# A change to a kernel

A Trainium2 kernel in raw Bass for eight cores. Each change is traced through the code before it is run; then its result is given, and at the end why.

## The inputs

From the reference program:

~~~python
D_MODEL = 2048
BATCH = 4
SEQ = 2048
DEPTH = 1
DEC_BATCH = 128
DEC_SEQ = 8
CHUNK = 128
A_WIDTH = 1024
A_GROUPS = 4
A_GROUP_DIM = A_WIDTH // A_GROUPS
B_WIDTH = 1024
CONV_W = 3
N_MEM = 256
X_HEADS = 4
X_HEAD_DIM = D_MODEL // X_HEADS
D_FF = 4 * D_MODEL
EPS = 1e-6
IN_WIDTHS = (A_WIDTH, A_WIDTH, B_WIDTH, B_WIDTH, B_WIDTH, D_MODEL, D_MODEL)
IN_WIDTH = sum(IN_WIDTHS)
IN_SPLITS = tuple(int(s) for s in np.cumsum(IN_WIDTHS)[:-1])
def setup_inputs(seed: int = 0) -> dict:
    key = jax.random.key(seed)
    ks = jax.random.split(key, 32)
    f32 = jnp.float32
    def nrm(k, shape, scale=1.0):
        return jax.random.normal(k, shape, f32) * scale
    def gain(k, shape):
        return 1.0 + 0.1 * jax.random.normal(k, shape, f32)
    return {
        "x_prompt": nrm(ks[0], (BATCH, SEQ, D_MODEL)),
        "x_sample": nrm(ks[1], (DEC_BATCH, DEC_SEQ, D_MODEL)),
        "state_conv": nrm(ks[2], (DEPTH, DEC_BATCH, CONV_W - 1, B_WIDTH)),
        "cache_mem_k": nrm(ks[3], (DEPTH, DEC_BATCH, N_MEM, X_HEADS, X_HEAD_DIM)),
        "cache_mem_v": nrm(ks[4], (DEPTH, DEC_BATCH, N_MEM, X_HEADS, X_HEAD_DIM)),
        "mem_prompt": nrm(ks[5], (BATCH, N_MEM, D_MODEL)),
        "norm_mix_g": gain(ks[6], (DEPTH, D_MODEL)),
        "w_in": nrm(ks[7], (DEPTH, D_MODEL, IN_WIDTH), D_MODEL ** -0.5),
        "ln_v_g": gain(ks[8], (DEPTH, A_WIDTH)),
        "ln_v_b": nrm(ks[9], (DEPTH, A_WIDTH), 0.02),
        "w_spatial": nrm(ks[10], (DEPTH, A_GROUPS, CHUNK, CHUNK), CHUNK ** -0.5),
        "b_spatial": gain(ks[11], (DEPTH, A_GROUPS, CHUNK)),
        "conv_w": nrm(ks[12], (DEPTH, CONV_W, B_WIDTH), CONV_W ** -0.5),
        "w_branch_a": nrm(ks[13], (DEPTH, A_WIDTH, D_MODEL), A_WIDTH ** -0.5),
        "w_branch_b": nrm(ks[14], (DEPTH, B_WIDTH, D_MODEL), B_WIDTH ** -0.5),
        "w_mix_out": nrm(ks[15], (DEPTH, D_MODEL, D_MODEL), D_MODEL ** -0.5),
        "norm_x_g": gain(ks[16], (DEPTH, D_MODEL)),
        "norm_mem_g": gain(ks[17], (DEPTH, D_MODEL)),
        "w_q": nrm(ks[18], (DEPTH, D_MODEL, D_MODEL), D_MODEL ** -0.5),
        "w_k": nrm(ks[19], (DEPTH, D_MODEL, D_MODEL), D_MODEL ** -0.5),
        "w_v": nrm(ks[20], (DEPTH, D_MODEL, D_MODEL), D_MODEL ** -0.5),
        "w_x_out": nrm(ks[21], (DEPTH, D_MODEL, D_MODEL), D_MODEL ** -0.5),
        "norm_mlp_g": gain(ks[22], (DEPTH, D_MODEL)),
        "w_up": nrm(ks[23], (DEPTH, D_MODEL, D_FF), D_MODEL ** -0.5),
        "w_down": nrm(ks[24], (DEPTH, D_FF, D_MODEL), D_FF ** -0.5),
        "norm_final_g": gain(ks[25], (D_MODEL,)),
    }
~~~

## The kernel

This version passes the check below. Parts that the changes do not touch are left out, as marked.

~~~python
import numpy as np
from contextlib import ExitStack
import concourse.bass as bass
import concourse.mybir as mybir
from concourse.bass_utils import run_bass_kernel_spmd
F32 = mybir.dt.float32
BF16 = mybir.dt.bfloat16
AF = mybir.ActivationFunctionType
ALU = mybir.AluOpType
AX = mybir.AxisListType
NCORES = 8
P = 128
D = 2048
KC = 16
NPR = 1024
NSM = 128
TO = NPR + NSM
TX = TO + 2
NT = 3
NW = TO // NT
AW = 1024
EPS = 1e-6
OFF_U, OFF_V, OFF_B, OFF_C, OFF_XIN, OFF_GA, OFF_GB = 0, 1024, 2048, 3072, 4096, 5120, 7168
SCALE = 512 ** -0.5
NB = 3
NKV = 7
SLAB = 4096
BLK = 1024
TH = TO // 2
TQ = TH // 2
PRODS = (2, 5, 1, 4, 3, 7, 6)
V_AFTER = {"cx1": 0, "bu0": 1, "bu1": 2, "bu2": 3, "bu3": 4, "bu4": 5, "bu5": 6, "bu6": 7}
CXBU = ["cx0", "cx1"] + [n for c in range(6) for n in ("bu%d" % c, "cx%d" % (c + 2))] + ["bu6", "bu7"]
def pe_order():
    o = [("x", k) for k in range(KC)]
    for s in range(3):
        for ti in range(9):
            if s or ti >= 7:
                o.append(("v", s, ti))
            if (s, ti) == (1, 3):
                o += [("rb", 0, 0), ("rb", 0, 1)]
            if (s, ti) == (1, 5):
                o.append(("rb", 0, 2))
            if s == 2 and ti < 4:
                o.append(("ms", ti))
            if (s, ti) == (2, 7):
                o.append(("mb",))
    for n in CXBU:
        c = int(n[2])
        o += [("C", c), ("I", c)] if n[:2] == "cx" else [("B", c), ("Z", c), ("U", c)]
        if n in V_AFTER:
            o += [("V", V_AFTER[n], 0), ("V", V_AFTER[n], 1)]
    for jj in range(8):
        j = 2 * jj
        o += [("GA", j), ("GA", j + 1), ("GB", j), ("GB", j + 1), ("K", j), ("K", j + 1)]
        o += [("BA", j), ("BB", j), ("BA", j + 1), ("BB", j + 1)]
    for k in range(KC):
        o.append(("mix", k))
        if k:
            o.append(("st", 1, k - 1))
    o += [("qs",), ("st", 1, 15), ("qse",)]
    for c in range(4):
        o.append(("q", 0, c))
        o += [("k", 0, b) for b in range((0, 7, 10, 13)[c], (7, 10, 13, 16)[c])]
    o += [("sp", 0, p) for p in range(4)]
    for h in range(1, 4):
        n_vv = (0, 2, 2, 2, 2, 2, 3, 3) if h > 1 else (0, 0, 0, 4, 3, 3, 3, 3)
        o.append(("ss", h - 1))
        for i in range(8):
            o.append(("q" if i % 2 else "qa", h, i // 2))
            if i == 0:
                o.append(("ts", h - 1))
            if h == 1 and i in (1, 2):
                o.append(("tp", 0, i - 1))
            o += [("vv", h - 1, b) for b in range(sum(n_vv[:i]), sum(n_vv[:i + 1]))]
        o += [("pv", h - 1, 0), ("pv", h - 1, 1), ("sp", h, 0), ("pv", h - 1, 2), ("pv", h - 1, 3)]
        for k in range(KC):
            o += [("xo", h - 1, k), ("k", h, k)]
            if k in (3, 6, 9):
                o.append(("sp", h, k // 3))
            if k in (13, 15):
                o.append(("tp", h, (k - 13) // 2))
    o += [("ss", 3)] + [("pv", 3, c) for c in range(4)]
    for k in range(KC):
        o.append(("xp", k))
        if k == 0:
            o.append(("ts", 3))
        if k >= 2:
            o.append(("st", 2, k - 2))
        if k >= 1:
            o.append(("vv", 3, k - 1))
    o.append(("vv", 3, 15))
    o += [("xs", 0), ("xs", 1), ("st", 2, 14), ("st", 2, 15), ("sts", 2), ("up", 0, 0), ("rb", 2, 0), ("rb", 2, 1),
          ("rb", 2, 2), ("up", 0, 1)]
    o += [("up", 0, j) for j in range(2, KC)]
    for fg in range(4):
        if fg:
            o += [("up", fg, j) for j in range(KC)]
        for m in range(8):
            for i in PRODS:
                if i == 6 and fg == 3 and m:
                    o.append(("st3", m - 1))
                o.append(("dm", fg, m, i))
    o += [("st3", 7), ("rbf",)]
    return o
def act_order():
    o = [("sq", 0, k) for k in range(KC)] + [("rs", 0)]
    for s in range(3):
        for ti in range(9):
            o += [("vc", s, ti), ("vs", s, ti)]
            if (s, ti) == (1, 3):
                o += [("rbc", 0, 0), ("rbc", 0, 1)]
            if (s, ti) == (1, 5):
                o.append(("rbc", 0, 2))
            if (s, ti) in ((1, 5), (1, 7), (2, 1), (2, 3)):
                o.append(("msq", {(1, 5): 0, (1, 7): 1, (2, 1): 2, (2, 3): 3}[s, ti]))
            if (s, ti) == (2, 4):
                o.append(("mrs",))
    o += [("mbc",), ("lnsq",)] + [("vn", ti) for ti in range(9)]
    for c in range(8):
        o += [(n, c) for n in ("cs", "t0", "t0s", "pl", "pss")]
        if c:
            o += [("Vb", c - 1, 0), ("Vo", c - 1), ("Vb", c - 1, 1)]
    o += [("Vb", 7, 0), ("Vo", 7), ("Vb", 7, 1)]
    for jj in range(8):
        j = 2 * jj
        o += [("sg", j, 0), ("sg", j + 1, 0), ("sg", j, 1), ("sg", j + 1, 1)]
    for k in range(KC):
        o += [("sq", 1, k), ("xn", 1, k)]
    o.append(("rs", 1))
    o += [("stc", 0)] + [("ex", 0, t) for t in range(8)]
    for h in range(1, 4):
        o += [("sex", h - 1), ("tsc", h - 1)]
        if h == 1:
            o += [("tpc", 0, 0), ("tpc", 0, 1)]
        o += [("osc", h - 1), ("pvc", h - 1, 0), ("pvc", h - 1, 2)]
        o += [("ex", h, t) for t in range(8)] + [("tpc", h, 0), ("stc", h), ("tpc", h, 1)]
    o += [("sex", 3), ("pvc", 3, 0), ("pvc", 3, 2), ("tsc", 3)]
    for k in range(KC):
        o.append(("sq", 2, k))
        if k % 2:
            o.append(("xn", 2, k))
    o += [("osc", 3), ("sqs", 2), ("rs", 2)] + [("rbc", 2, t) for t in range(3)]
    for fg in range(4):
        o += [("us", fg, j) for j in range(KC)]
    o += [("sq", 3, k) for k in range(KC)] + [("rs", 3)]
    return o
def dve_order():
    o = [("c", i) for i in range(4)] + [("X", k) for k in range(KC)]
    o += [("rc", 0), ("dg", 0), ("dgh",), ("c", 4), ("c", 5), ("rr",)]
    o += [("mn", q) for q in range(4)] + [("mrc",), ("mdg",)]
    o += [("ln", i) for i in range(9)]
    def tiles(*ts):
        return [(n, t) for t in ts for n in (("lg", "lb") if t < 8 else ("lg", "lf", "lb"))]
    def cx(c):
        return [("t1", c), ("t1h", c)], [(n, c) for n in ("p01", "p2", "ps", "ph", "a1", "a1s", "a2", "a2s", "cr")]
    for n in CXBU:
        c = int(n[2])
        if n[:2] == "cx":
            a, b = cx(c)
            if c == 0:
                o += tiles(0, 1) + a + tiles(2, 3) + b + tiles(4)
            elif c == 1:
                o += a + tiles(5, 6) + b + tiles(7, 8)
            else:
                o += a + b
        else:
            o += [(m, c) for m in ("yb", "z01", "z2", "zr", "zs", "zrs", "ya")]
    for jj in range(8):
        j = 2 * jj
        o += [("g", j, 0), ("g", j + 1, 0), ("g", j, 1), ("g", j + 1, 1)]
        o += [("Kb", j), ("Ko", j), ("Kb", j + 1), ("Ko", j + 1)]
        o += [("ma", j), ("mc", j), ("mm", j), ("ma", j + 1), ("mc", j + 1), ("mm", j + 1)]
    o += [("r1", k) for k in range(KC)] + [("rc", 1)]
    o += [("qs",)] + [("q", 0, c) for c in range(4)]
    for p in range(4):
        o += [("mx", 0, p), ("nm", 0, p)]
    for h in range(1, 4):
        o += [("smx", h - 1), ("snm", h - 1)]
        if h == 1:
            o.append(("ri", 0))
        o += [("sri", h - 1), ("spn", h - 1)]
        if h == 1:
            o.append(("pn", 0))
        o += [("q", h, c) for c in range(4)]
        o += [("pvc", h - 1, 1), ("mx", h, 0), ("nm", h, 0), ("pvc", h - 1, 3)]
        for k in range(KC):
            o.append(("xo", h - 1, k))
            if k in (3, 6, 9):
                o += [("mx", h, k // 3), ("nm", h, k // 3)]
            if k == 11:
                o += [("ri", h), ("pn", h)]
    o += [("smx", 3), ("snm", 3), ("sri", 3), ("spn", 3), ("pvc", 3, 1), ("pvc", 3, 3)]
    for k in range(KC):
        o.append(("xp", k))
        if k % 2 == 0:
            o.append(("xn", 2, k))
    o += [("xsa", 0), ("xsa", 1), ("xns",), ("rc", 2), ("dg", 2)]
    for fg in range(4):
        for c in range(8):
            if c == 7:
                o += [("wp", fg, 0), ("w1", fg, 0)]
            o.append(("ur", fg, 2 * c))
            if c:
                o += [(n, fg, c - 1) for n in ("h1", "h2", "h3", "h4")]
            o.append(("ur", fg, 2 * c + 1))
        o += [(n, fg, 7) for n in ("h1", "h2", "h3", "h4")]
        for m in range(8):
            o += [(n, fg, m) for n in ("w3", "w4", "d2", "d5", "d1", "d4", "d3")]
            if m < 7:
                o += [("wp", fg, m + 1), ("w1", fg, m + 1)]
            o += [("d7", fg, m), ("d6", fg, m)]
            if fg == 3 and m:
                o.append(("ss", m - 1))
    o += [("ss", 7), ("rc", 3), ("dg", 3)] + [("y", k) for k in range(KC)]
    return o
def slab_order():
    o = [(("v", s), "w_vx", s, ("v", max(s - 1, 0), 8)) for s in range(4)]
    for n in CXBU:
        c = int(n[2])
        if n[:2] == "cx":
            o.append((("cx", c), "w_cx", c, ("I", c)))
        else:
            o.append((("bu", c), "w_bu", c, ("U", c)))
        if n in V_AFTER:
            s = V_AFTER[n]
            o.append((("V", s), "w_v", s, ("V", s, 1)))
    for jj in range(8):
        o += [(("GA", jj), "w_ga", jj, ("GA", 2 * jj + 1)), (("GB", jj), "w_gb", jj, ("GB", 2 * jj + 1)),
              (("K", jj), "w_k", jj, ("K", 2 * jj + 1)), (("AB", jj), "w_ab", jj, ("BB", 2 * jj + 1))]
    o += [(("mix", s), "w_mix", s, ("mix", 2 * s + 1)) for s in range(8)]
    o += [(("q", 0, i), "w_q", i, ("q", 0, 2 * i + 1)) for i in range(2)]
    for h in range(1, 4):
        o += [(("q", h, i), "w_q", 2 * h + i, ("q", h, 2 * i + 1)) for i in range(2)]
        o += [(("xo", h - 1, i), "w_xo", 2 * (h - 1) + i, ("xo", h - 1, 8 * i + 7)) for i in range(2)]
    o += [(("xo", 3, i), "w_xo", 6 + i, ("xs", 1)) for i in range(2)]
    for fg in range(4):
        o += [(("up", fg, i), "w_up", 8 * fg + i, ("up", fg, 2 * i + 1)) for i in range(8)]
        o += [(("down", fg, i), "w_down", 8 * fg + i, ("dm", fg, i, 6)) for i in range(8)]
    return o
def set_units():
    o = []
    for u in pe_order():
        n = u[0]
        if n == "C":
            o.append((u, "dve", ("t1h", u[1])))
        elif n == "I":
            o.append((u, "dve", ("ph", u[1])))
        elif n == "B":
            o.append((u, "dve", ("yb", u[1])))
        elif n == "U":
            o.append((u, "dve", ("ya", u[1])))
        elif n in ("GA", "GB"):
            o.append((u, "dve", ("g", u[1], 0 if n == "GA" else 1)))
        elif n in ("BA", "BB"):
            o.append((u, "dve", ("ma" if n == "BA" else "mc", u[1])))
        elif n == "mix":
            o.append((u, "dve", ("r1", u[1])))
        elif n == "qa" or (n == "q" and u[1] == 0):
            o.append((("q", u[1], u[2]), "dve", ("q", u[1], u[2])))
        elif n == "sp" and u[1] == 0 and u[2] != 2:
            o.append((u, "act", ("ex", 0, 2 * u[2] + 1)))
        elif n == "pv":
# ... lines 264 to 271 left out
def build_program():
    nc = bass.Bass("TRN2", target_bir_lowering=False)
    def din(name, shape):
        return nc.dram_tensor(name, list(shape), F32, kind="ExternalInput").ap()
    def dout(name, shape):
        return nc.dram_tensor(name, list(shape), F32, kind="ExternalOutput").ap()
# ... lines 278 to 282 left out
    W = {n: din(n, [cnt, P, SLAB]) for n, cnt in (
        ("w_vx", 4), ("w_cx", 8), ("w_bu", 8), ("w_ga", 8), ("w_gb", 8), ("w_ab", 8), ("w_k", 8), ("w_v", 8),
        ("w_mix", 8), ("w_q", 8), ("w_xo", 8), ("w_up", 32), ("w_down", 32))}
    gains = din("gains", [P, 5, KC])
# ... lines 287 to 296 left out
    convs_o = dout("convs", [P, 8, 16, 2])
    chunkv_o = dout("chunkv", [NSM, AW])
    PE = {n: i + 1 for i, n in enumerate(pe_order())}
    ACT = {n: i + 1 for i, n in enumerate(act_order())}
    DVE = {n: i + 1 for i, n in enumerate(dve_order())}
# ... lines 302 to 306 left out
    def slab_in(i):
        return 16 * sum(slab_slot[j] == slab_slot[i] for j in range(2, i + 1))
    def slab_before(i):
        return max(j for j in range(i) if slab_slot[j] == slab_slot[i])
    def v_number(s, ti):
        return ti - 7 if s == 0 else 2 + 9 * (s - 1) + ti
    def v_bank_reader(n):
        if n < 6:
            return ("vs", 0, n)
        m = n - 6
        return ("vs", 0, 7 + m) if m < 2 else ("vs", 1 + (m - 2) // 9, (m - 2) % 9)
# ... lines 318 to 325 left out
    with es:
        def sb(name, shape, dt=F32):
            return es.enter_context(nc.sbuf_tensor(name, list(shape), dt))
        def pst(name, shape, dt=F32):
            return es.enter_context(nc.psum_tensor(name, list(shape), dt))
        BIG = sb("BIG", [P, 16 * TX // 2 + 16 * TO // 2])
        X = BIG[:, 0:8 * TX].bitcast(BF16).rearrange("p (k t) -> p k t", k=KC)
        Y = BIG[:, 8 * TX:8 * TX + 8 * TO].bitcast(BF16).rearrange("p (k t) -> p k t", k=KC)
        R = BIG[:, 0:16 * TO].rearrange("p (k t) -> p k t", k=KC)
        Mr = sb("M", [P, 8 * TO])
        vraw = Mr[:, :].rearrange("p (i n) -> p i n", i=9)
        Mb = Mr[:, :].bitcast(BF16)
        M = Mb.rearrange("p (k t) -> p k t", k=KC)
        H = M
        Q = Mb[:, 0:4 * TO].rearrange("p (c t) -> p c t", c=4)
        O = Mb[:, 4 * TO:8 * TO].rearrange("p (c t) -> p c t", c=4)
        pn = Mb[:, 8 * TO:8 * TO + 2048].rearrange("p (t m) -> p t m", t=8)
        expf = Mr[:, 5632:7680].rearrange("p (t m) -> p t m", t=8)
        PT = Mb[:, 15360:15360 + 2 * TO].rearrange("p (a t) -> p a t", a=2)
# ... lines 345 to 356 left out
        G = Zr[:, 3204:3204 + 4 * TO].rearrange("p (q t) -> p q t", q=4)
        UW = sb("UW", [P, 4096 + 2308 + 1536 + 256])
        Ur = UW[:, 0:4096]
        mst = Ur[:, :].rearrange("p (k m) -> p k m", k=KC)
        KT = Ur[:, 0:2048].bitcast(BF16).rearrange("p (k m) -> p k m", k=KC)
        Vb = Ur[:, 2048:4096].bitcast(BF16).rearrange("p (a d) -> p a d", a=2)
        HS = UW[:, 0:12 * TH].bitcast(BF16).rearrange("p (c q t) -> p c q t", c=8, q=3)
        tu = UW[:, 12 * TH:12 * TH + TO]
        sqsm = Ur[:, 2 * TO:2 * TO + 1024].bitcast(BF16).rearrange("p (k t) -> p k t", k=KC)
        wbuf = sb("wbuf", [P, NB, SLAB], BF16)
        S = UW[:, 4096:6404]
# ... lines 368 to 378 left out
        CA = UW[:, 6404:7940]
# ... lines 380 to 409 left out
        PS = pst("PS", [P, 8, 512])
# ... lines 411 to 416 left out
        def sem(name):
            return es.enter_context(nc.semaphore(name))
        pe_unit, act_op, dve_op = sem("pe_unit"), sem("act_op"), sem("dve_op")
# ... lines 420 to 425 left out
        xr_in = [sem("xr_in%d" % k) for k in range(KC)]
        kst_out = sem("kst_out")
        chunkv_out, conv_out, y_out = sem("chunkv_out"), sem("conv_out"), sem("y_out")
        block = es.enter_context(nc.Block())
        def t3(ap):
            return ap.rearrange("p (a t) -> p a t", a=NT)
        def q2(ap):
            return ap.rearrange("p (a t) -> p a t", a=2)
        def twice(ap):
            return ap.unsqueeze(1).to_broadcast([P, 2, 2, TQ])
        def h_of(j):
            return j // 2 + 8 * (j % 2)
        def vb_of(s, ti):
            return vbank[ti] if s == 0 and ti < 7 else vbank[v_number(s, ti) % 6]
        def v_cols(s):
            return slice(0, 512) if s == 0 else slice(256 + 256 * s, 512 + 256 * s)
        def acc_of(u):
            return acc[set_at[u] % 2]
        def sp_bank(h, p):
            return mb[1][:, :] if h or p == 2 else acc_of(("sp", h, p))[:, 0, :]
        @block.sync
        def _(e):
            e.dma_start(out=gn[:, :, :], in_=gains[:, :, :]).then_inc(gn_in, 16)
            for k in range(KC):
                if k == 3:
                    e.dma_start(out=ident_f[:, :], in_=ident[:, :]).then_inc(ident_in, 16)
                if k >= 3:
                    e.wait_ge(act_op, ACT["sq", 0, k - 3])
                    e.wait_ge(dve_op, DVE["X", k - 3])
                e.dma_start(out=xs[k % 3], in_=xT[k, :, :]).then_inc(xs_in[k % 3], 16)
            e.dma_start(out=mst, in_=mem[:, :, :]).then_inc(mem_in, 16)
            for dst, src in ((cw[:, :, :], cwt[:, :, :]), (sconvT, sconv[:, :, :]),
                             (bspb.rearrange("p g t -> p (g t)").unsqueeze(1), bsp[0:1, :].partition_broadcast(P))):
                e.dma_start(out=dst, in_=src).then_inc(const_in, 16)
            e.dma_start(out=lng.unsqueeze(1), in_=lnv[0:1, :].partition_broadcast(P)).then_inc(lnv_in, 16)
            e.dma_start(out=lnb.unsqueeze(1), in_=lnv[1:2, :].partition_broadcast(P)).then_inc(lnv_in, 16)
            e.wait_ge(dve_op, DVE["lf", 8])
            e.dma_start(out=chunkv_o[:, :], in_=vraw[:, 8, :]).then_inc(chunkv_out, 16)
            for s in range(8):
                e.wait_ge(act_op, ACT["Vo", s])
                e.dma_start(out=mv_o[:, s * 256:(s + 1) * 256], in_=kst).then_inc(kst_out, 16)
            e.wait_ge(act_op, ACT["pss", 7])
            e.dma_start(out=convp_o[:, :, :], in_=pl[:, :, :]).then_inc(conv_out, 16)
            e.dma_start(out=convs_o[:, :, :, :], in_=pss).then_inc(conv_out, 16)
            for m in range(8):
                e.wait_ge(dve_op, DVE["Ko", 2 * m + 1])
                e.dma_start(out=mk_o[:, 2 * m:2 * m + 2, :],
                            in_=kst.rearrange("p (a n) -> p a n", a=2)).then_inc(kst_out, 16)
            e.wait_ge(pe_unit, PE["GB", 15])
            for k in range(8):
                e.dma_start(out=R[:, k, :], in_=xT[k, :, 0:TO]).then_inc(xr_in[k], 16)
            e.wait_ge(pe_unit, PE["BB", 15])
            for k in range(8, KC):
                e.dma_start(out=R[:, k, :], in_=xT[k, :, 0:TO]).then_inc(xr_in[k], 16)
            for k in range(KC):
                e.wait_ge(dve_op, DVE["y", k])
                e.dma_start(out=y_o[k, :, :], in_=R[:, k, :]).then_inc(y_out, 16)
            e.wait_ge(y_out, 16 * KC)
            e.wait_ge(conv_out, 32)
            e.wait_ge(chunkv_out, 16)
            e.wait_ge(kst_out, 16 * 16)
        @block.gpsimd
        def _(e):
            for i in range(4):
                if i >= 2:
                    e.wait_ge(dve_op, DVE["X", 3 * i - 5])
                e.dma_start(out=wbuf[:, i // 2, (i % 2) * 2048:(i % 2) * 2048 + 2048],
                            in_=W["w_vx"][i // 2, :, (i % 2) * 2048:(i % 2) * 2048 + 2048]).then_inc(v_in[i], 16)
            e.wait_ge(dve_op, DVE["X", 8])
            loads = []
            for i, (name, w, row, last) in enumerate(slabs):
                if i < 2:
                    continue
                need = PE[slabs[slab_before(i)][3]] if i >= NB else 0
                loads.append((need, i, "w", i))
            for i, u in enumerate(kv_units):
                need = PE[kv_units[i - NKV]] if i >= NKV else PE["mix", 0]
                loads.append((need, PE[u], u[0], i))
# ... lines 504 to 519 left out
        def _(e):
            def slab(name, nk=KC):
                i = slab_at[name]
                e.wait_ge(w_in[slab_slot[i]], slab_in(i))
                return wbuf[:, slab_slot[i], :].rearrange("p (k n) -> p k n", k=nk)
            def take_set(u):
                n = set_at[u]
                if n >= 2:
                    _, eng, op = sets[n - 2]
                    if eng == "act":
                        e.wait_ge(act_op, ACT[op])
                    else:
                        e.wait_ge(dve_op, DVE[op])
                else:
                    e.wait_ge(act_op, ACT["vs", 2, 8])
                return acc[n % 2]
            def linear(a, wb, col, src, k0=0, ks=range(KC), nk=KC, halo=False):
                for k in ks:
                    for t in range(NT):
                        w = NW + 2 if halo and t == NT - 1 else NW
                        m = e.matmul(a[:, t, 0:w], lhsT=wb[:, k0 + k, col:col + P],
                                     rhs=src[:, k0 + k, t * NW:t * NW + w], start=(k == 0), stop=(k == nk - 1))
                return m
            def stat(bank, k, tiles):
                for t in range(tiles):
                    c0 = t * P if t < 9 else TX - P
                    m = e.matmul(bank[:, t:t + 1], lhsT=sqr[:, k % 2, c0:c0 + P], rhs=ones_b[:, 0:1],
                                 start=(k == 0 and t == 0), stop=(k == KC - 1), skip_group_check=True)
                return m
            for u in pe_order():
# ... lines 550 to 563 left out
                    n = 256 if s else 512
                    if s:
                        wb = slab(("v", s + 1))
                    e.wait_ge(act_op, ACT[v_bank_reader(v_number(s, ti))])
                    for k in range(KC):
                        m = e.matmul(vb_of(s, ti)[:, 0:n], lhsT=X[:, k, ti * P:(ti + 1) * P], rhs=wb[:, k, :],
                                     start=(k == 0), stop=(k == KC - 1))
                    m.then_inc(pe_unit, 1)
                elif kind == "rb":
                    n, t = u[1], u[2]
                    if t == 0:
                        e.wait_ge(dve_op, DVE["dgh",] if n == 0 else DVE["dg", n])
                    if t == 2:
                        e.wait_ge(act_op, ACT["rbc", n, 0])
                    if n == 0 and t == 0:
                        e.wait_ge(act_op, ACT["vs", 0, 6])
                    m = e.matmul(mb[t % 2][:, 0:NW], lhsT=ones_f[:, :],
                                 rhs=dg[:, 3 * t:3 * t + 3, :].rearrange("p i t -> p (i t)"), start=True, stop=True)
                    if n == 0 and t == 2:
                        m = e.matmul(mb[0][:, NW:NW + 2], lhsT=ones_f[:, :], rhs=dgh, start=True, stop=True)
                    m.then_inc(pe_unit, 1)
                elif kind in ("C", "I"):
                    a = take_set(u)
                    wb = slab(("cx", u[1]))
                    linear(a, wb, 0 if kind == "C" else P, X, halo=True).then_inc(pe_unit, 1)
                elif kind in ("B", "U"):
                    a = take_set(u)
                    wb = slab(("bu", u[1]))
                    if kind == "U":
                        e.matmul(a[:, 0, NW:NW + P], lhsT=Y[:, u[1], NPR:TO], rhs=WsT[:, 1, u[1] // 2, :], start=True,
                                 stop=True)
                    linear(a, wb, 0 if kind == "B" else P, X).then_inc(pe_unit, 1)
                elif kind == "Z":
                    c = u[1]
                    if c == 0:
                        e.wait_ge(dve_op, DVE["lb", 8])
                    e.wait_ge(act_op, ACT["Vb", c, 1])
                    for ti in range(8):
                        m = e.matmul(mb[ti // 4][:, (ti % 4) * P:(ti % 4 + 1) * P], lhsT=Y[:, c, ti * P:(ti + 1) * P],
                                     rhs=WsT[:, 0, c // 2, :], start=True, stop=True)
                    m.then_inc(pe_unit, 1)
                elif kind in ("GA", "GB"):
                    a = take_set(u)
                    wb = slab((kind, u[1] // 2))
                    linear(a, wb, (u[1] % 2) * P, X).then_inc(pe_unit, 1)
                elif kind in ("BA", "BB"):
                    a = take_set(u)
                    wb = slab(("AB", u[1] // 2))
                    if u == ("BA", 0):
                        e.wait_ge(dve_op, DVE["ya", 7])
                    linear(a, wb, (u[1] % 2) * P, Y, 0 if kind == "BA" else 8, range(8), 8).then_inc(pe_unit, 1)
                elif kind == "ms":
                    q = u[1]
                    e.wait_ge(act_op, ACT["msq", q])
                    if q == 0:
                        e.wait_ge(act_op, ACT["rbc", 0, 1])
                    for kk in range(4):
                        for mt in range(2):
                            m = e.matmul(mb[1][:, mt:mt + 1], lhsT=msq[:, q % 2, kk, mt * P:(mt + 1) * P],
                                         rhs=ones_b[:, 0:1], start=(q == 0 and kk == 0 and mt == 0),
                                         stop=(q == 3 and kk == 3), skip_group_check=True)
                    m.then_inc(pe_unit, 1)
                elif kind == "mb":
                    e.wait_ge(dve_op, DVE["mdg",])
                    e.wait_ge(act_op, ACT["rbc", 0, 2])
                    e.matmul(mb[0][:, 0:256], lhsT=ones_f[:, :], rhs=mdg.rearrange("p i m -> p (i m)"), start=True,
                             stop=True).then_inc(pe_unit, 1)
                elif kind == "K":
                    n = u[1]
                    wb = slab(("K", n // 2))
                    if n < 2:
                        e.wait_ge(dve_op, DVE["z2", 7])
                    if n >= 2:
                        e.wait_ge(dve_op, DVE["Ko", n - 2])
                    for k in range(KC):
                        m = e.matmul(mb[n % 2][:, 0:256], lhsT=wb[:, k, (n % 2) * P:(n % 2 + 1) * P], rhs=mnT[:, k, :],
                                     start=(k == 0), stop=(k == KC - 1))
                    m.then_inc(pe_unit, 1)
                elif kind == "V":
                    s, mt = u[1], u[2]
                    wb = slab(("V", s))
                    if s:
                        e.wait_ge(dve_op, DVE["z01" if mt == 0 else "z2", s - 1])
                    else:
                        e.wait_ge(act_op, ACT["mbc",])
                        e.wait_ge(dve_op, DVE["mn", 3])
                    for k in range(KC):
                        m = e.matmul(mb[mt][:, 0:256], lhsT=mnT[:, k, mt * P:(mt + 1) * P], rhs=wb[:, k, :],
                                     start=(k == 0), stop=(k == KC - 1))
                    m.then_inc(pe_unit, 1)
                elif kind == "mix":
                    k = u[1]
                    a = take_set(u)
                    wb = slab(("mix", k // 2))
                    if k == 0:
                        e.wait_ge(dve_op, DVE["mm", 13])
                        linear(a, wb, 0, M, ks=range(14))
                        e.wait_ge(dve_op, DVE["mm", 15])
                        linear(a, wb, 0, M, ks=range(14, KC)).then_inc(pe_unit, 1)
                    else:
                        linear(a, wb, (k % 2) * P, M).then_inc(pe_unit, 1)
                elif kind == "st":
                    n, k = u[1], u[2]
                    e.wait_ge(act_op, ACT["sq", n, k])
                    if n == 1 and k == 0:
                        e.wait_ge(dve_op, DVE["Ko", 15])
                    if n == 2 and k == 0:
                        e.wait_ge(act_op, ACT["tsc", 3])
                    stat(mb[0] if n == 2 else mb[1], k, 8 if n == 2 else 9).then_inc(pe_unit, 1)
                elif kind in ("qs", "qse"):
                    ws = [slab(("q", 0, i)) for i in range(2)]
                    e.wait_ge(act_op, ACT["xn", 1, 14 if kind == "qs" else 15])
                    for k in (range(15) if kind == "qs" else range(15, KC)):
                        for c in range(4):
                            m = e.matmul(mb[0][:, c * P:(c + 1) * P], lhsT=ws[c // 2][:, k, (c % 2) * P:(c % 2 + 1) * P],
                                         rhs=X2[:, k, NPR:TO], start=(k == 0 and c == 0), stop=(k == KC - 1),
                                         skip_group_check=True)
                    m.then_inc(pe_unit, 1)
                elif kind == "q" and u[1] == 0:
# ... lines 683 to 713 left out
                elif kind == "k":
# ... lines 715 to 718 left out
                    if b == 0:
                        e.wait_ge(dve_op, DVE["q", h, 3] if h else DVE["qs",])
                        if h:
                            e.wait_ge(act_op, ACT["tsc", h - 1])
                    for mt in range(2):
                        for c in range(4):
                            m = e.matmul(mb[0][:, mt * P + 8 * b:mt * P + 8 * b + 8],
                                         lhsT=kk[:, c, mt * P:(mt + 1) * P], rhs=Q[:, c, NPR + 8 * b:NPR + 8 * b + 8],
                                         start=(c == 0), stop=(c == 3))
                    m.then_inc(pe_unit, 1)
                elif kind == "ss":
                    e.wait_ge(act_op, ACT["stc", u[1]])
                    for mt in range(2):
                        m = e.transpose(out=mb[0][:, 256 + mt * P:256 + (mt + 1) * P], in_=sts[:, mt * P:(mt + 1) * P],
                                        identity=ident_f[:, :])
                    m.then_inc(pe_unit, 1)
                elif kind == "tp":
                    h, mt = u[1], u[2]
                    if mt == 0:
                        e.wait_ge(dve_op, DVE["pn", h])
                    else:
                        e.wait_ge(act_op, ACT["tpc", h, 0])
                    o = mb[1][:, :].bitcast(BF16)
                    for t in range(8):
                        m = e.transpose(out=o[:, t * P:(t + 1) * P], in_=pn[:, t, mt * P:(mt + 1) * P],
                                        identity=ident_b[:, :])
                    m.then_inc(pe_unit, 1)
                elif kind == "ts":
                    e.wait_ge(dve_op, DVE["spn", u[1]])
                    o = mb[0][:, 0:128].bitcast(BF16)
                    for mt in range(2):
                        m = e.transpose(out=o[:, mt * P:(mt + 1) * P], in_=pns[:, mt * P:(mt + 1) * P],
                                        identity=ident_b[:, :])
                    m.then_inc(pe_unit, 1)
                elif kind == "vv":
# ... lines 754 to 760 left out
                    for c in range(4):
                        for mt in range(2):
                            m = e.matmul(mb[1][:, c * P + 8 * b:c * P + 8 * b + 8], lhsT=vk[:, mt, c * P:(c + 1) * P],
                                         rhs=PT[:, mt, NPR + 8 * b:NPR + 8 * b + 8], start=(mt == 0), stop=(mt == 1))
                    m.then_inc(pe_unit, 1)
                elif kind == "pv":
# ... lines 767 to 770 left out
                    for hf in range(2):
                        for mt in range(2):
                            m = e.matmul(a[:, hf, :], lhsT=Vb[:, mt, (4 * h + c) * P:(4 * h + c + 1) * P],
                                         rhs=PT[:, mt, hf * 512:(hf + 1) * 512], start=(mt == 0), stop=(mt == 1))
                    m.then_inc(pe_unit, 1)
                elif kind == "xo":
# ... lines 777 to 901 left out
        def _(e):
            for u in act_order():
# ... lines 904 to 939 left out
                elif kind == "vc":
                    s, ti = u[1], u[2]
                    e.wait_ge(pe_unit, PE["x", 15] if s == 0 and ti < 7 else PE["v", s, ti])
                    n = 256 if s else 512
                    e.activation(out=vraw[:, ti, v_cols(s)], in_=vb_of(s, ti)[:, 0:n], func=AF.Copy,
                                 accum_out=vsum[:, ti, s:s + 1]).then_inc(act_op, 1)
                elif kind == "vs":
# ... lines 947 to 952 left out
                elif kind == "rbc":
# ... lines 954 to 956 left out
                    e.copy(out=rbc[:, t * NW:t * NW + w], in_=mb[t % 2][:, 0:w]).then_inc(act_op, 1)
                elif kind == "lnsq":
                    e.wait_ge(dve_op, DVE["ln", 5])
                    e.activation(out=lnt[:, 6, :], in_=lnt[:, 5, :], func=AF.Sqrt, scale=1.0, bias=epsc).then_inc(
                        act_op, 1)
                elif kind == "vn":
                    ti = u[1]
                    if ti == 0:
                        e.wait_ge(act_op, ACT["lnsq",])
                        e.wait_ge(dve_op, DVE["ln", 8])
                    e.activation(out=vraw[:, ti, :], in_=vraw[:, ti, :], func=AF.Identity, scale=lnt[:, 4, ti:ti + 1],
                                 bias=lnt[:, 5, ti:ti + 1]).then_inc(act_op, 1)
                elif kind == "cs":
# ... lines 970 to 1001 left out
                elif kind == "mrs":
                    e.wait_ge(pe_unit, PE["ms", 3])
                    e.activation(out=mrt, in_=mb[1][:, 0:2], func=AF.Sqrt, scale=1.0 / D, bias=epsc).then_inc(act_op, 1)
                elif kind == "mbc":
                    e.wait_ge(pe_unit, PE["mb",])
                    e.copy(out=rbm, in_=mb[0][:, 0:256]).then_inc(act_op, 1)
                elif kind == "sg":
# ... lines 1009 to 1011 left out
                    e.activation(out=G[:, q, :], in_=G[:, q, :], func=AF.Sigmoid).then_inc(act_op, 1)
                elif kind == "Vb":
                    s, mt = u[1], u[2]
                    e.wait_ge(pe_unit, PE["V", s, mt])
                    e.activation(out=Vb[:, mt, s * 256:(s + 1) * 256], in_=mb[mt][:, 0:256], func=AF.Copy,
                                 scale=mrt[:, mt:mt + 1]).then_inc(act_op, 1)
                elif kind == "Vo":
                    s = u[1]
                    if s:
# ... lines 1021 to 1057 left out
        def _(e):
            for u in dve_order():
# ... lines 1060 to 1100 left out
                elif kind == "ln":
# ... lines 1102 to 1108 left out
                    if i == 6:
                        e.wait_ge(act_op, ACT["lnsq",])
                    else:
                        e.wait_ge(dve_op, DVE[u] - 1)
# ... lines 1113 to 1135 left out
                elif kind == "lg":
                    t = u[1]
                    if t == 0:
                        e.wait_ge(lnv_in, 32)
                    e.wait_ge(act_op, ACT["vn", t])
                    e.tensor_tensor(out=vraw[:, t, :], in0=vraw[:, t, :], in1=lng, op=ALU.mult).then_inc(dve_op, 1)
                elif kind == "lf":
                    e.wait_ge(dve_op, DVE["lg", u[1]])
                    e.tensor_tensor(out=vraw[:, 8, :], in0=vraw[:, 8, :], in1=lnb, op=ALU.add).then_inc(dve_op, 1)
                elif kind == "lb":
                    t = u[1]
                    o = Y[:, 0:8, t * P:(t + 1) * P]
                    src = vraw[:, t, :].rearrange("p (c n) -> p c n", c=8)
                    if t < 8:
                        e.wait_ge(dve_op, DVE["lg", t])
                        e.tensor_tensor(out=o, in0=src, in1=lnb.rearrange("p (c n) -> p c n", c=8),
                                        op=ALU.add).then_inc(dve_op, 1)
                    else:
                        e.wait_ge(dve_op, DVE["lf", 8])
                        e.tensor_copy(out=o, in_=src).then_inc(dve_op, 1)
                elif kind == "t1":
# ... lines 1157 to 1209 left out
                elif kind == "yb":
# ... lines 1211 to 1213 left out
                    e.tensor_tensor(out=t3(Y[:, 8 + c, :]), in0=acc_of(("B", c))[:, :, 0:NW], in1=t3(conv[:, c % 2, :]),
                                    op=ALU.mult).then_inc(dve_op, 1)
                elif kind == "z01":
                    c = u[1]
                    e.wait_ge(pe_unit, PE["Z", c])
                    if c:
                        e.wait_ge(dve_op, DVE["ya", c - 1])
                    e.tensor_tensor(out=tz[:, 0:4 * P].rearrange("p (i t) -> p i t", i=4),
                                    in0=mb[0][:, :].rearrange("p (i t) -> p i t", i=4),
                                    in1=bspb[:, c // 2, :].unsqueeze(1).to_broadcast([P, 4, P]),
                                    op=ALU.add).then_inc(dve_op, 1)
                elif kind == "z2":
                    c = u[1]
                    e.tensor_tensor(out=tz[:, 4 * P:8 * P].rearrange("p (i t) -> p i t", i=4),
# ... lines 1228 to 1230 left out
                elif kind == "zr":
                    e.wait_ge(dve_op, DVE["z2", u[1]])
                    e.tensor_tensor(out=tz[:, 0:NPR], in0=tz[:, 0:NPR], in1=rbc[:, 0:NPR], op=ALU.mult).then_inc(
                        dve_op, 1)
# ... lines 1235 to 1276 left out
                elif kind == "mm":
                    j = u[1]
                    if j == 0:
                        e.wait_ge(chunkv_out, 16)
                    e.wait_ge(dve_op, DVE["mc", j])
                    e.tensor_tensor(out=M[:, j, :], in0=G[:, 2 * (j % 2), :], in1=G[:, 2 * (j % 2) + 1, :],
# ... lines 1283 to 1461 left out
_CACHE = {}
def _program():
    if "nc" not in _CACHE:
        _CACHE["nc"] = build_program()
    return _CACHE["nc"]
def _slabs(w, ncol=256):
    rows, cols = w.shape
    return np.ascontiguousarray(w.reshape(rows // P, P, cols // ncol, ncol).transpose(2, 1, 0, 3)).reshape(
        cols // ncol, P, -1)
def _make_in_maps(x_prompt, x_sample, state_conv, cache_mem_k, cache_mem_v, mem_prompt,
           norm_mix_g, w_in, ln_v_g, ln_v_b, w_spatial, b_spatial, conv_w,
           w_branch_a, w_branch_b, w_mix_out, norm_x_g, norm_mem_g, w_q, w_k, w_v,
           w_x_out, norm_mlp_g, w_up, w_down, norm_final_g):
    f = np.float32
    A = lambda a: np.ascontiguousarray(np.asarray(a, dtype=f))
    x_prompt, x_sample = A(x_prompt), A(x_sample)
    state_conv, cache_mem_k, cache_mem_v, mem_prompt = A(state_conv), A(cache_mem_k), A(cache_mem_v), A(mem_prompt)
    def fm(gv):
        return np.asarray(gv, dtype=f).reshape(KC, P).T
# ... lines 1481 to 1493 left out
    def cols(off, n=AW):
        return wi[:, off:off + n].reshape(D, n // P, P)
    def pair(a, b):
        return np.concatenate([a, b], axis=2).reshape(D, -1)
# ... lines 1498 to 1503 left out
    shared = dict(
# ... lines 1505 to 1507 left out
        w_gb=_slabs(wi[:, OFF_GB:OFF_GB + D]), w_ab=_slabs(np.concatenate([wa, wb], axis=0)),
        w_k=_slabs(A(w_k[0])), w_v=_slabs(A(w_v[0])), w_mix=_slabs(A(w_mix_out[0])), w_q=_slabs(A(w_q[0])),
        w_xo=np.ascontiguousarray(w_xo).reshape(8, P, SLAB), w_up=_slabs(w_u), w_down=w_dn,
        gains=gains, cwt=cwt, lnv=lnv, wsp=wsp, bsp=bsp, ident=ident, triu=triu)
# ... lines 1512 to 1555 left out
def kernel(**inputs):
    in_maps = _make_in_maps(**inputs)
    nc = _program()
    res = run_bass_kernel_spmd(nc, in_maps, core_ids=list(range(NCORES)))
    return _assemble(res.results)
~~~

## The check

Each version is built for the chip and then run in the instruction-level simulator with its race detector on. The run must end, and the outputs must be finite and agree with the reference within bounds. A version can fail by a data race, a semaphore race, a deadlock, NaN or inf, wrong values, a read of memory that it has not written, or a refusal by the build. The simulator fills memory that was never written with NaN and refuses most reads of bytes that still belong to an earlier tile.

## Change 1, to the kernel above

~~~diff
--- before.py
+++ after.py
@@ -29,7 +29,6 @@
 TH = TO // 2
 TQ = TH // 2
 PRODS = (2, 5, 1, 4, 3, 7, 6)
-V_AFTER = {"cx1": 0, "bu0": 1, "bu1": 2, "bu2": 3, "bu3": 4, "bu4": 5, "bu5": 6, "bu6": 7}
 CXBU = ["cx0", "cx1"] + [n for c in range(6) for n in ("bu%d" % c, "cx%d" % (c + 2))] + ["bu6", "bu7"]
 def pe_order():
     o = [("x", k) for k in range(KC)]
@@ -45,11 +44,10 @@
                 o.append(("ms", ti))
             if (s, ti) == (2, 7):
                 o.append(("mb",))
+    o += [("V", s, mt) for s in range(8) for mt in range(2)]
     for n in CXBU:
         c = int(n[2])
         o += [("C", c), ("I", c)] if n[:2] == "cx" else [("B", c), ("Z", c), ("U", c)]
-        if n in V_AFTER:
-            o += [("V", V_AFTER[n], 0), ("V", V_AFTER[n], 1)]
     for jj in range(8):
         j = 2 * jj
         o += [("GA", j), ("GA", j + 1), ("GB", j), ("GB", j + 1), ("K", j), ("K", j + 1)]
@@ -116,12 +114,12 @@
                 o.append(("msq", {(1, 5): 0, (1, 7): 1, (2, 1): 2, (2, 3): 3}[s, ti]))
             if (s, ti) == (2, 4):
                 o.append(("mrs",))
-    o += [("mbc",), ("lnsq",)] + [("vn", ti) for ti in range(9)]
+    o += [("mbc",), ("lnsq",)]
+    for s in range(8):
+        o += [("vn", ti) for ti in ((0, 1, 2), (3, 4), (5, 6), (7, 8))[s]] if s < 4 else []
+        o += [("Vb", s, 0), ("Vo", s), ("Vb", s, 1)]
     for c in range(8):
         o += [(n, c) for n in ("cs", "t0", "t0s", "pl", "pss")]
-        if c:
-            o += [("Vb", c - 1, 0), ("Vo", c - 1), ("Vb", c - 1, 1)]
-    o += [("Vb", 7, 0), ("Vo", 7), ("Vb", 7, 1)]
     for jj in range(8):
         j = 2 * jj
         o += [("sg", j, 0), ("sg", j + 1, 0), ("sg", j, 1), ("sg", j + 1, 1)]
@@ -159,11 +157,8 @@
         if n[:2] == "cx":
             a, b = cx(c)
             if c == 0:
-                o += tiles(0, 1) + a + tiles(2, 3) + b + tiles(4)
-            elif c == 1:
-                o += a + tiles(5, 6) + b + tiles(7, 8)
-            else:
-                o += a + b
+                o += tiles(*range(9))
+            o += a + b
         else:
             o += [(m, c) for m in ("yb", "z01", "z2", "zr", "zs", "zrs", "ya")]
     for jj in range(8):
@@ -216,15 +211,13 @@
     return o
 def slab_order():
     o = [(("v", s), "w_vx", s, ("v", max(s - 1, 0), 8)) for s in range(4)]
+    o += [(("V", s), "w_v", s, ("V", s, 1)) for s in range(8)]
     for n in CXBU:
         c = int(n[2])
         if n[:2] == "cx":
             o.append((("cx", c), "w_cx", c, ("I", c)))
         else:
             o.append((("bu", c), "w_bu", c, ("U", c)))
-        if n in V_AFTER:
-            s = V_AFTER[n]
-            o.append((("V", s), "w_v", s, ("V", s, 1)))
     for jj in range(8):
         o += [(("GA", jj), "w_ga", jj, ("GA", 2 * jj + 1)), (("GB", jj), "w_gb", jj, ("GB", 2 * jj + 1)),
               (("K", jj), "w_k", jj, ("K", 2 * jj + 1)), (("AB", jj), "w_ab", jj, ("BB", 2 * jj + 1))]
@@ -597,7 +590,10 @@
                     c = u[1]
                     if c == 0:
                         e.wait_ge(dve_op, DVE["lb", 8])
-                    e.wait_ge(act_op, ACT["Vb", c, 1])
+                    if c:
+                        e.wait_ge(dve_op, DVE["z2", c - 1])
+                    else:
+                        e.wait_ge(act_op, ACT["Vb", 7, 1])
                     for ti in range(8):
                         m = e.matmul(mb[ti // 4][:, (ti % 4) * P:(ti % 4 + 1) * P], lhsT=Y[:, c, ti * P:(ti + 1) * P],
                                      rhs=WsT[:, 0, c // 2, :], start=True, stop=True)
@@ -643,7 +639,7 @@
                     s, mt = u[1], u[2]
                     wb = slab(("V", s))
                     if s:
-                        e.wait_ge(dve_op, DVE["z01" if mt == 0 else "z2", s - 1])
+                        e.wait_ge(act_op, ACT["Vo", s - 1] if mt == 0 else ACT["Vb", s - 1, 1])
                     else:
                         e.wait_ge(act_op, ACT["mbc",])
                         e.wait_ge(dve_op, DVE["mn", 3])
~~~

### Trace

1. The diff, hunk by hunk.
 - `V_AFTER` is removed; it was read only in `pe_order` and `slab_order`.
 - `pe_order`: the sixteen V units now stand together before `CXBU`. They write `mb[0]` and `mb[1]`, read `mnT` and count on `pe_unit`.
 - `act_order`: `vn` 0–8 is spread in groups over s = 0..3, each group followed by `Vb s 0`, `Vo s`, `Vb s 1`. The V copies no longer sit between the conv steps. Touched: `vraw`, `Vb`, `kst`, `mb`, `act_op`.
 - `dve_order`: all nine `tiles` come before cx0's steps. Touched: `vraw`, `Y`, `dve_op`.
 - `slab_order`: the eight w_v slabs become slabs 4..11, ahead of cx and bu. Touched: the `wbuf` slots.
 - Z: for c > 0 the wait is now `DVE["z2", c - 1]`; for c = 0 it is `ACT["Vb", 7, 1]`.
 - V: for s > 0 the wait is now on `ACT["Vo", s - 1]` (mt 0) or `ACT["Vb", s - 1, 1]` (mt 1).

2. V_AFTER. Both loops that used it are edited in the diff, and no other printed line names it. The names PE, ACT and DVE are built from the order lists, so numbers move with them. This closes.

3. First V unit. V(0,0) waits `ACT["mbc",]` and `DVE["mn", 3]`. Could `mb[0]` still be read by `mbc`? `mbc` is the copy `in_=mb[0][:, 0:256]`, and its count is waited for. For `mb[1]`: `mrs` reads `mb[1][:, 0:2]` and precedes `mbc` in ACT order, so act_op at `mbc`'s number covers it. `rbc 0 1` and `rbc 0 2` are earlier on ACT too. `Vb` lies in `Ur[:, 2048:4096]`, inside `mst`. Readers of `mst` in the mn and msq steps are covered by the wait on `mn 3` and by the ACT number of `mbc`, since the msq steps precede it. No fault among the printed lines.

4. Bank reuse between V units. V(1,0) overwrites `mb[0]`; its readers of unit 0 are `Vb 0 0` (`in_=mb[mt]`) and `Vo 0`, whose source line is left out but whose place between the two Vb steps and whose output `mv_o` fit `mb[0]`. The wait `ACT["Vo", 0]` covers both, as `Vb 0 0` is numbered one lower. V(1,1) waits `Vb 0 1`, the reader of `mb[1]`. A middle unit, s = 4, has the same pair, with Vo 3 and Vb 3 1. Last, s = 7, Vo 6 and Vb 6 1. Bank order holds.

5. Z. Z(0) waits `Vb 7 1`, numbered after every other Vb and Vo, so both mb banks are read out. Z(1) waits `z2` of c = 0; `z01` is lower-numbered on DVE and reads `mb[0]`. K's later wait on `z2 7` is untouched. This closes.

6. The DVE reorder. `tiles(0..8)` gives lg/lb 0..7, then lg 8, lf 8, lb 8, all ahead of `t1 0`. `lg t` holds `e.wait_ge(act_op, ACT["vn", t])`. Thus DVE blocks until `vn 8` is done before it takes up any cx step. PE's C(0) and I(0) need only slabs and `vs 2 8` or an earlier set, but C(1) needs the set freed by `t1h 0`; PE runs these only after all V units anyway. So what does `vn 8` depend on?

7. The ACT order, by hand: mbc, lnsq, vn 0, vn 1, vn 2, Vb 0 0, Vo 0, Vb 0 1, vn 3, vn 4, Vb 1 0, Vo 1, Vb 1 1, vn 5, vn 6, Vb 2 0, Vo 2, Vb 2 1, vn 7, vn 8, Vb 3 0, and so on. `vn 8` is issued after Vo 1 and Vo 2. The stream is in order, so a wait that blocks at Vo 1 blocks `vn 8`.

8. Does Vo 1 wait on something? Its code begins `s = u[1]` and `if s:`; the guarded line is left out. What must it be? The sync block sends `in_=kst` to `mv_o` for each s with one and the same `kst`, no slot index, and `.then_inc(kst_out, 16)`. Vo s therefore overwrites the buffer that DMA s-1 reads. Only the completion of that DMA can order the overwrite, and its only signal is `kst_out`. A step guarded by s > 0 must wait for 16·s there, unless the passing code raced. The Trainium skill's DMA page says that only the full increment of 16 shows a DMA's data moved, so for Vo 1 the value is 16.

9. When does `kst_out` reach 16? The sync stream reads, in order:
 `e.wait_ge(dve_op, DVE["lf", 8])`
 `e.dma_start(out=chunkv_o[:, :], in_=vraw[:, 8, :])`
 then `for s in range(8): e.wait_ge(act_op, ACT["Vo", s])` with the `mv_o` DMA.
 The first `mv_o` DMA is issued only after `lf 8` on DVE. The diff does not touch this block. No other DMA raises `kst_out` sooner: the `mk_o` DMAs follow in the same stream.

10. What does `lf 8` need? `e.wait_ge(dve_op, DVE["lg", 8])`, and `lg 8` needs `ACT["vn", 8]`. The cycle: Vo 1 on ACT needs kst_out ≥ 16; that needs sync past `lf 8`; that needs `lg 8`; that needs `vn 8`; `vn 8` stands after Vo 1 on ACT. act_op stops at the number of `Vb 1 0`; DVE has done lg/lb 0..4 and waits at `lg 5` for `vn 5`, which is also behind Vo 1. PE waits at V(2,0) for `Vo 1`. Nothing can move.

11. Did the old order have this cycle? All nine `vn` came straight after `lnsq`, and Vo 0 only after conv step 1; `lf 8` therefore depended on no Vo. The interleave alone makes the cycle. Moving V early without splitting `vn` around Vo would not have placed `vn 8` behind Vo 1.

12. Remaining places. Slabs 4..11: V(s) is last used by `("V", s, 1)`, and `slab_before` takes the previous slab in the slot; PE's slab use order v, V, cx, bu matches `slab_order`. The gpsimd loads are partly left out, but no printed line breaks this. The place of `kst` in memory is left out; an early Vo 0 could meet another tenant of those bytes, which cannot be judged from the printed lines.

13. Weighing. The certain fault on every schedule is the cycle of step 10, resting on one unseen line whose content is forced by the single `kst` buffer. A race from the unseen aliasing of `kst` is only possible. The forecast is a run that stops with ACT at Vo 1, sync at `lf 8`, DVE at `lg 5` and PE at V(2,0).

Verdict before the run: it deadlocks (chance of passing: 4 in 100).

### Result

The version deadlocked.

~~~text
DeadlockException: Deadlock detected!
simulate(): machine quiescent with 5 timeline(s) still parked — deadlock:
  Core 0: ACT waits for SP, SP waits for DVE, DVE waits for ACT.
  Core 0: ACT is stuck at I-18161 (EventSemaphore, just before kernel.py:1018): kst_out (Sem142) is 0 and must be >= 16. SP I-99 (DMACopy, kernel.py:459) would add 16, but comes 3 instructions after I-96, where SP is stuck; 15 more instructions would add to it.
  Core 0: SP is stuck at I-96 (EventSemaphore, just before kernel.py:456): dve_op (Sem102) is 51 and must be >= 59. DVE I-18852 (TensorTensor, kernel.py:1137) would add 1, but comes 1 instruction after I-18851, where DVE is stuck; 1009 more instructions would add to it.
  Core 0: DVE is stuck at I-18851 (EventSemaphore, just before kernel.py:1137): act_op (Sem101) is 90 and must be >= 93. ACT I-18162 (Activation, kernel.py:1018) would add 1, but comes 1 instruction after I-18161, where ACT is stuck; 302 more instructions would add to it.
  Core 0: PE is stuck at I-1536 (EventSemaphore, just before kernel.py:647): act_op (Sem101) is 90 and must be >= 91. ACT I-18162 (Activation, kernel.py:1018) would add 1, but comes 1 instruction after I-18161, where ACT is stuck; 302 more instructions would add to it.
  Core 0: PL is stuck at I-211 (EventSemaphore, just before kernel.py:505): pe_unit (Sem100) is 48 and must be >= 50. PE I-1552 (Matmult, kernel.py:647) would add 1, but comes 16 instructions after I-1536, where PE is stuck; 752 more instructions would add to it.
~~~

## Trying a fix

Step 10 found this cycle: ACT at Vo 1 needs kst_out 16, SP needs dve_op 59 for `lf 8`, and DVE at `lg 5` needs act_op 93 from `vn 5`. SP must issue the first `mv_o` transfer without waiting for `lf 8`; moving chunkv behind the loop keeps the interleave.

~~~diff
--- before.py
+++ after.py
@@ -453,9 +453,9 @@
             e.dma_start(out=lng.unsqueeze(1), in_=lnv[0:1, :].partition_broadcast(P)).then_inc(lnv_in, 16)
             e.dma_start(out=lnb.unsqueeze(1), in_=lnv[1:2, :].partition_broadcast(P)).then_inc(lnv_in, 16)
-            e.wait_ge(dve_op, DVE["lf", 8])
-            e.dma_start(out=chunkv_o[:, :], in_=vraw[:, 8, :]).then_inc(chunkv_out, 16)
             for s in range(8):
                 e.wait_ge(act_op, ACT["Vo", s])
                 e.dma_start(out=mv_o[:, s * 256:(s + 1) * 256], in_=kst).then_inc(kst_out, 16)
+            e.wait_ge(dve_op, DVE["lf", 8])
+            e.dma_start(out=chunkv_o[:, :], in_=vraw[:, 8, :]).then_inc(chunkv_out, 16)
             e.wait_ge(act_op, ACT["pss", 7])
             e.dma_start(out=convp_o[:, :, :], in_=pl[:, :, :]).then_inc(conv_out, 16)
~~~

SP now waits only for Vo 0 before raising kst_out, so Vo 1 can go on and the later `vn` steps release DVE. The V units need no `lf 8`. The later chunkv read of `vraw` is still protected by the `chunkv_out` wait in `mm 0`. The remaining risk is that `kst` or another left-out buffer shares bytes with something still live now that Vo runs early; the printed lines give no sign of it. Chance of passing: 82 in 100.

The patched version passed the check.

The pass confirms that the cycle is gone and that no second fault showed; the patched version was not run on a chip. The patch cures the fault and gives up only the early issue of the `chunkv_o` transfer, now behind all eight `mv_o` transfers. The cause's "SP must issue" is too strong: placing all nine `vn` before Vo 0 in `act_order` would also break the cycle. "SP now waits only for Vo 0" leaves out earlier waits such as `DVE["X", k - 3]`, already met.

## Why change 1 failed

Each engine's stream stops at an unmet wait, and nothing behind it in that stream is issued; this rule comes from the code and the message. Before the change all nine `vn` preceded every Vo in `act_order`, and Vo 0 came only after conv step 1, so the `lf 8` wait in front of the `mv_o` loop needed no Vo. These are real semaphore waits, so a chip would hang too.

The trace in hindsight. The forecast before the run of change 1 was right. Steps 7 to 10 decided it and hold. Step 8 inferred the left-out wait of Vo from the single `kst`, and the message confirms it. Steps 3, 4 and 12 rested partly on left-out lines: the mn and msq sources, Vo's source bank, the slab loads and the memory of `kst`. The patched version keeps the V reorder, the new waits, the slab order and the interleave of `vn` with Vo, so the simulator reported nothing against those, the `kst` doubt included.

To carry over. When work on one engine is interleaved with steps that wait for a DMA out of a reused staging buffer, check whether the issuing queue holds an earlier wait that now depends, directly or through other engines, on work placed behind those steps.
